# One transformer layer with differential attention, gated delta rule, FFN and PLE

A Trainium2 kernel in raw Bass, and a series of changes to it. Each change is traced through the code, then its result is given.

Weight chunks are loaded by the sync engine into `raw`, rounded into `whi` by the scalar engine or Pool, and subtracted by Pool into `wlo`; the tensor engine multiplies each chunk in three passes of high and low parts. `arrived`, `high_ready`, `low_ready`, `product_ready` and `bank_free` carry each chunk from stage to stage by its running number or, for `arrived` and `bank_free`, by its count within its slot or bank. A software-pipelined loop over heads interleaves attention for head `h + 1`, the chunked delta rule for head `h` and the projections for heads `h` to `h + 2`, with the scalar and vector engines passing intermediate tiles to and from PSUM. After the heads come the gated mix, the output projection, a three-part FFN and the PLE tail, which transposes each 128-column block and stores it. Every cross-engine order is a hand-written semaphore count.

## The inputs

The reference program's inputs, by name, type and shape:

~~~text
x: float32 [1, 512, 1024]
p: float32 [1, 1, 512, 256]
w_in: float32 [1, 1024, 9232]
attn_norm: float32 [1, 1024]
qnorm_a: float32 [1, 64]
knorm_a: float32 [1, 64]
lam_a: float32 [1, 4, 64]
subln_a: float32 [1, 128]
rel_bias: float32 [32, 8]
conv_b: float32 [1, 4, 3072]
a_log_b: float32 [1, 8]
dt_bias_b: float32 [1, 8]
onorm_b: float32 [1, 128]
w_br_a: float32 [1, 1024, 1024]
w_br_b: float32 [1, 1024, 1024]
w_out: float32 [1, 1024, 1024]
ffn_norm: float32 [1, 1024]
w_up: float32 [1, 1024, 5632]
conv_ff: float32 [1, 3, 5632]
conv_ff_bias: float32 [1, 5632]
w_down: float32 [1, 2816, 1024]
ple_norm: float32 [1, 1024]
w_ple_gate: float32 [1, 1024, 1024]
w_ple_proj: float32 [1, 256, 1024]
~~~

## The kernel

This version passes the check below. Parts that the changes do not touch are left out, as marked.

~~~python
import math
from contextlib import ExitStack
import numpy as np
import concourse.bass as bass
from concourse import mybir
F32 = mybir.dt.float32
F32R = mybir.dt.float32r
ALU = mybir.AluOpType
ACT = mybir.ActivationFunctionType
AX_X = mybir.AxisListType.X
P = 128
T = 512
NT = T // P
D = 1024
KD = D // P
H = 8
CH = 64
NC = T // CH
LEVELS = (1, 2, 4, 8, 16, 32)
FF = 2816
KF = FF // P
PLE = 256
KP = PLE // P
EPS = 1e-6
NEG = -1e30
LAM_INIT = 0.8 - 0.6 * math.exp(0.0)
COLS = {"qa": 0, "ka": D, "va": 2 * D, "qb": 3 * D, "kb": 4 * D, "vb": 5 * D, "zb": 6 * D,
        "ba": 7 * D, "g0": 7 * D + 16, "g1": 8 * D + 16}
C_ID, C_FLIP, C_CUM, C_HALF, C_ONES, C_MASK, C_LEVEL, C_HOT = 0, 1, 2, 3, 4, 5, 6, 12
CONST_COLS = C_HOT * P + 384
LINE = 384
PA_ATTN, PA_FFN, PA_PLE, PA_CONV, PA_QN, PA_KN, PA_SUB, PA_ON = 0, 8, 16, 24, 120, 121, 122, 123
PA_TAP = (128, 128 + 44, 256)
PA_FBIAS = 256 + 44
# ... lines 35 to 38 left out
    def put(n, a):
        c[:, n * P:(n + 1) * P] = a
# ... lines 41 to 73 left out
    def at(self, n, turn=0):
        turn, n = turn + n // len(self.slots), n % len(self.slots)
        s, b = self.slots[n], self.banks[n]
        return Chunk(turn * len(self.slots) + (self.first + n), s,
                     turn * self.slots.count(s) + (self.slot0.get(s, 0) + self.slots[:n].count(s) + 1),
                     b, turn * self.banks.count(b) + (self.bank0.get(b, 0) + self.banks[:n].count(b)))
TURN = ("qa", "ka", "zb", "qb", "kb", "vb", "va")
LEAD = ("qa", "ka", "qb", "kb", "vb", "va")
LATE = ("zb", "qb", "kb", "vb")
LAST = ("zb",)
AHEAD = {"qa": 2, "ka": 2, "va": 2, "qb": 1, "kb": 1, "vb": 1, "zb": 0}
# ... lines 85 to 104 left out
FFN_PARTS = (8, 8, 6)
FFN_FIRST = (0, 8, 16)
FFN_ORDER = (("up", 0), ("up", 1), ("down", 0), ("up", 2), ("down", 1), ("down", 2))
FFN_HALF = (0, 1, 0)
def build(nc, x, p, w_in, attn_norm, qnorm_a, knorm_a, lam_a, subln_a, rel_bias, conv_b, a_log_b,
# ... lines 110 to 113 left out
    with ctx:
        def sb(name, shape, dt=F32, stack=ctx):
            return stack.enter_context(nc.sbuf_tensor(name, shape, dt))
        sems = {}
        def sem(name):
            if name not in sems:
                sems[name] = ctx.enter_context(nc.semaphore(name))
            return sems[name]
# ... lines 122 to 129 left out
        def const(n):
            return sq[:, n * P:(n + 1) * P]
# ... lines 132 to 187 left out
        x1 = sb("x1", [P, KD, T], F32, ws)
        late = ExitStack()
        fa_hi = sb("fa_hi", [P, 16, T], F32R, late)
        fa_lo = sb("fa_lo", [P, 16, T], F32R, late)
        sqn = [sb(f"sqn{n}", [P, T], F32, late) for n in range(2)]
        rs = sb("rs", [P, T], F32, late)
        late.close()
        late = ExitStack()
        y_tok = sb("y_tok", [P, NT, D], F32, late)
        yg = sb("yg", [P, T], F32, late)
        yT = [sb(f"yT{n}", [P, T], F32, late) for n in range(2)]
        late.close()
        ws.close()
        bank = [ctx.enter_context(nc.psum_tensor(f"bank{b}", [P, T], F32)) for b in range(8)]
        def tiles(b):
            return bank[b][:, :].rearrange("p (t c) -> p t c", c=P)
        dram_line = nc.dram_tensor("bias_line", (H, LINE), F32, kind="Internal").ap()
        w_in0, w_up0, w_down0, gate0, proj0 = w_in[0], w_up[0], w_down[0], w_ple_gate[0], w_ple_proj[0]
        bra0, brb0, wout0 = w_br_a[0], w_br_b[0], w_out[0]
        ss0, rs0, lam_s, nlam, gq8, gsub, alexp = (sm[:, 0:4], sm[:, 4:8], sm[:, 8:10], sm[:, 10:11],
# ... lines 208 to 210 left out
        def gt(n):
            return gates[:, n, :, :]
        def gcols(n, h):
            return gates[:, n, :, bass.ds(h, 1)]
        def dyn(t, i):
            return t[:, bass.ds(i, 1), :].rearrange("p a t -> p (a t)")
        def col(n, i=None):
            return pt[:, n:n + 1] if i is None else pt[:, bass.ds(i + n, 1)]
        arrived = [sem(f"w_arrived{s}") for s in range(4)]
# ... lines 220 to 223 left out
        def _(sp):
            def load(c, w, col0, k=KD, row0=0):
                if not isinstance(c.number, int):
                    split = sp.to_reg(c.number - 2)
                    sp.wait_ge(sem("consts_in"), 16)
                    sp.wait_ge(low_ready, split)
                elif c.number > 2:
                    sp.wait_ge(low_ready, c.number - 2)
                src = w[row0:row0 + k * P, bass.ds(col0, P)].rearrange("(k p) n -> p k n", p=P)
                sp.dma_start(raw[c.slot][:, 0:k, :], src).then_inc(arrived[c.slot], 16)
            for t in range(NT):
                sp.dma_start(x_tok[:, t, :], x[0, t * P:(t + 1) * P, :]).then_inc(sem(f"x_in{t}"), 16)
                if t == 0:
                    sp.dma_start(sq[:, :], consts[:, 0:C_HOT * P]).then_inc(sem("consts_in"), 16)
            rows = [
                (0, PA_ATTN, attn_norm[0].rearrange("(r c) -> r c", c=P)),
# ... lines 240 to 287 left out
            for name, part in FFN_ORDER:
                if name == "up":
# ... lines 290 to 293 left out
                    if part == 0:
                        sp.wait_ge(product_ready, stream.up[0].first)
                        sp.dma_start(p_tok[:, :, :], p[0, 0].rearrange("(t q) c -> q t c", q=P)).then_inc(sem("p_in"), 16)
                else:
# ... lines 298 to 308 left out
            with sp.Fori(0, KD) as n:
                sp.wait_ge(sem("y_ready"), n + 1)
                sp.dma_start(out[0, :, bass.ds(n * P, P)].rearrange("(t p) c -> p t c", p=P),
                             y_tok[:, :, bass.ds(n * P, P)]).then_inc(sem("stored"), 16)
            sp.wait_ge(sem("stored"), 16 * KD)
        @block.gpsimd
        def _(pool):
            def split(c, k=KD):
                pool.wait_ge(high_ready, c.number + 1)
                pool.tensor_tensor(wlo[c.slot][:, 0:k, :], raw[c.slot][:, 0:k, :],
                                   whi[c.slot][:, 0:k, :].bitcast(F32), ALU.subtract).then_inc(low_ready, 1)
            def both(c):
                if isinstance(c.number, int):
                    come, multiplied = c.arrival * 16, c.number - 2
                else:
                    come, multiplied = pool.to_reg(c.arrival * 16), pool.to_reg(c.number - 2)
                    pool.wait_ge(sem("consts_in"), 16)
                pool.wait_ge(arrived[c.slot], come)
                pool.wait_ge(product_ready, multiplied)
                pool.tensor_copy(whi[c.slot][:, :, :], raw[c.slot][:, :, :]).then_inc(high_ready, 1)
                split(c)
            for c in [stream.ba.at(0)] + [stream.first.at(n) for n in range(3)] + [stream.lead.at(n) for n in range(3)]:
                split(c)
            for n in range(3, 6):
                both(stream.lead.at(n))
            with pool.Fori(0, H - 2) as h:
                for n in range(7):
                    both(stream.heads.at(n, h))
            for n in range(4):
                both(stream.late.at(n))
            both(stream.last.at(0))
            for n in range(3):
                both(stream.mix.at(n))
            split(stream.mix.at(3))
            with pool.Fori(1, KD) as n:
                for q in range(4):
                    split(stream.mix.at(q, n))
            segments = [(stream.out, [KD] * 4)]
            for name, part in FFN_ORDER:
                if name == "up":
                    segments.append((stream.up[part], [KD] * 4))
                else:
                    segments.append((stream.down[part], [FFN_PARTS[part]] * 4))
            segments.append((stream.ple, [KD, KP] * 2))
            for seg, ks in segments:
                with pool.Fori(0, seg.turns) as n:
                    for q in range(4):
                        split(seg.at(q, n), ks[q])
        @block.tensor
        def _(pe):
            for name in ("a_turned", "a_scores",):
                pe.sem_inc(sem(name), 1)
            def gemm(c, x_hi, x_lo, k=KD, x0=0, more=None, signal=True):
                pe.wait_ge(low_ready, c.number + 1)
                if not isinstance(c.uses, int) or c.uses > 0:
                    pe.wait_ge(bank_free[c.bank], c.uses)
                acc = bank[c.bank][:, :]
                for i in range(k):
                    for n, (w, xx) in enumerate(((whi, x_hi), (whi, x_lo), (wlo, x_hi))):
                        last = i == k - 1 and n == 2
                        mm = pe.matmul(acc, w[c.slot][:, i, :], xx[:, x0 + i, :],
                                       start=(i == 0 and n == 0), stop=last)
                    if i < k - 1:
                        yield
                if more is not None:
                    mm = more(acc)
                mm.then_inc(product_ready, 1)
                yield
            def run(*gens):
                for g in gens:
                    for _ in g:
                        pass
            class Fill:
                def __init__(self, *gens):
                    self.gens = list(gens)
# ... lines 384 to 391 left out
                def rest(self):
                    while self.gens:
                        self.step()
# ... lines 395 to 399 left out
            pe.transpose(bank[7][:, P:P + 88], prow[0:88, 1, :], ident[0:88, 0:88])
            pe.transpose(bank[7][:, 2 * P:2 * P + 88], prow[0:88, 2, :], ident[0:88, 0:88]).then_inc(sem("params_T"), 1)
            pe.matmul(bank[6][0:H, 0:LINE], tab[:, :], hot[:, :], start=True, stop=True).then_inc(sem("line_mm"), 1)
            for c in range(KD):
# ... lines 404 to 430 left out
            def qk_sum(h, n, c):
                pe.wait_ge(sem("a_sq"), h * 2 + (n + 1))
                pe.matmul(bank[c.bank][:, :], half, sqr[n][:, :], start=True, stop=True).then_inc(sem("a_sum"), 1)
            def v_turn(h):
                pe.wait_ge(sem("va_raw"), h + 1)
                pe.wait_ge(sem("oa_done"), h + 1)
                for t in range(NT):
                    mm = pe.transpose(bank[4][:, t * P:(t + 1) * P], va_raw[:, t * P:(t + 1) * P], ident)
                mm.then_inc(sem("va_T"), 1)
            qk_sum(0, 0, stream.first.at(0))
            qk_sum(0, 1, stream.first.at(1))
            pe.wait_ge(sem("bias_ready"), H // 2)
            def scores(h, i):
                if i == 0:
                    pe.wait_ge(sem("qka_ready"), h * 2 + 3)
                    if not isinstance(h, int) or h > 0:
                        pe.wait_ge(sem("b_r"), h * 2)
                else:
                    pe.wait_ge(sem("a_wT"), h * 4 + i)
                for j in range(2):
                    s = slice(64 * j, 64 * j + 64)
                    mm = pe.matmul(bank[3 + j][:, 0:(i + 1) * P], qa[s, i * P:(i + 1) * P],
                                   ka[s, 0:(i + 1) * P], start=True, stop=True)
                mm.then_inc(sem("a_scores"), 1)
            def turn_w(h, i):
                pe.wait_ge(sem("a_w"), h * 4 + (i + 1))
                for t in range(i + 1):
                    mm = pe.transpose(bank[3][:, t * P:(t + 1) * P], pr[0][:, t * P:(t + 1) * P], ident)
                mm.then_inc(sem("a_turned"), 1)
# ... lines 460 to 466 left out
            def b_sum(h, n):
                pe.wait_ge(sem("b_sq"), h * 2 + (n + 1))
                pe.wait_ge(sem("oa_done"), h + 2)
                pe.matmul(bank[3 + n][:, :], ones, sqb[n][:, :], start=True, stop=True).then_inc(sem("b_sum"), 1)
            def turn(h, at, fill, delta=True, attention=True, more_a=True):
                a = h + 1
                f = Fill(*fill)
# ... lines 474 to 580 left out
                    if delta:
                        pe.wait_ge(sem("state"), h * 9 + 9)
                    for t in range(NT):
                        mm = pe.transpose(tiles(7)[:, t, :], gcol[:, t, :], ident)
                    mm.then_inc(sem("g_rows"), 1)
                    b_sum(a, 1)
                if delta:
                    pe.wait_ge(sem("ob_sq"), h + 1)
                    pe.matmul(bank[5][:, :], ones, sqo[:, :], start=True, stop=True).then_inc(sem("ob_sum"), 1)
            F_ = (4, 6, 5, 2, 2, 2)
            def fill_of(seg, names, h=0):
                return [gemm(seg.at(n, h), hn_hi, hn_lo) for n in range(len(names))]
            def place(seg, names, h=0):
                return lambda name: seg.at(names.index(name), h)
            turn(-1, place(stream.lead, LEAD), fill_of(stream.lead, LEAD), delta=False)
            with pe.Fori(0, H - 2) as h:
                turn(h, place(stream.heads, TURN, h), fill_of(stream.heads, TURN, h))
            turn(H - 2, place(stream.late, LATE), fill_of(stream.late, LATE), more_a=False)
            turn(H - 1, None, [gemm(c, hn_hi, hn_lo) for c in (stream.last.at(0), stream.mix.at(0), stream.mix.at(1))],
# ... lines 600 to 611 left out
            def norm_sum(stage, c):
                pe.wait_ge(sem("n_sq"), stage * KD + c + 1)
                pe.matmul(bank[4][:, :], ones, (sqn, (s0, tn))[stage][c % 2][:, :], start=(c == 0),
                          stop=(c == KD - 1)).then_inc(sem("n_sum"), 1)
            for n in range(KD):
                c = stream.out.at(n % 4, n // 4)
                def residual(acc, n=n):
                    for t in range(NT):
                        mm = pe.matmul(acc[:, t * P:(t + 1) * P], x_back[:, t, n * P:(n + 1) * P], ident,
                                       start=False, stop=True, skip_group_check=True)
                    return mm
# ... lines 623 to 627 left out
            for name, part in FFN_ORDER:
                first_k, k = 8 * FFN_HALF[part], FFN_PARTS[part]
                if name == "up":
                    with pe.Fori(0, k // 2) as n:
                        for q in range(4):
                            run(gemm(stream.up[part].at(q, n), hn_hi, hn_lo))
                    if part == 0:
                        pe.wait_ge(sem("p_in"), 16)
                        for c in range(KP):
                            for t in range(NT):
                                mm = pe.transpose(tiles(5 + c)[:, t, :], p_tok[:, t, c * P:(c + 1) * P], ident)
                            mm.then_inc(sem("p_T"), 1)
                        pe.wait_ge(sem("p_split"), KP)
                else:
                    pe.wait_ge(sem("fa_lo"), FFN_FIRST[part] + k)
                    if part < 2:
                        with pe.Fori(0, KD // 4) as n:
                            for q in range(4):
                                run(gemm(stream.down[part].at(q, n), fa_hi, fa_lo, k, first_k))
                    else:
                        for n in range(KD):
                            run(gemm(stream.down[part].at(n), fa_hi, fa_lo, k, first_k))
                            if n > 0:
                                norm_sum(1, n - 1)
            norm_sum(1, KD - 1)
            pe.wait_ge(sem("n_split"), 2 * KD)
            def turn_y(c, q):
                pe.wait_ge(sem("yT"), c + 2)
                for t in range(NT):
                    mm = pe.transpose(tiles(5)[:, t, :], yT[q][:, t * P:(t + 1) * P], ident)
                mm.then_inc(sem("y_T"), 1)
            def ple(n, q):
                run(gemm(stream.ple.at(2 * q, n), hn_hi, hn_lo))
                run(gemm(stream.ple.at(2 * q + 1, n), p_hi, p_lo, KP))
            ple(0, 0)
            with pe.Fori(0, KD // 2 - 1) as n:
                for q in range(2):
                    ple(n, 1 + q)
                    turn_y(2 * n + q, q)
            ple(KD // 2 - 1, 1)
            turn_y(KD - 2, 0)
            turn_y(KD - 1, 1)
        @block.scalar
        def _(act):
            for name in ("a_exp",):
                act.sem_inc(sem(name), 1)
            def done(ins, name, value):
                ins.then_inc(sem(name) if isinstance(name, str) else name, 1)
                act.wait_ge(sem(name) if isinstance(name, str) else name, value)
            def rsqrt(dst, src, scale, names, value, eps=None):
                done(nc.scalar.activation(dst, src, ACT.Ln, bias=sm[:, 28:29], scale=scale), names[0], value)
                done(nc.scalar.activation(dst, dst, ACT.Exp, scale=-0.5), names[1], value)
            def high(c):
                act.wait_ge(arrived[c.slot], c.arrival * 16)
                if not isinstance(c.number, int) or c.number > 2:
                    act.wait_ge(product_ready, c.number - 2)
                done(nc.scalar.activation(whi[c.slot][:, :, :], raw[c.slot][:, :, :], ACT.Copy), high_ready, c.number + 1)
            act.preload_act_table_set("natural_log_exp_and_others")
# ... lines 686 to 700 left out
            def prep_qk(h, n, c):
                dst = (qa_raw, ka_raw)[n]
                act.wait_ge(product_ready, c.number + 1)
                act.wait_ge(sem("qka_ready"), h * 2 + 1)
                done(nc.scalar.activation(dst[:, :], bank[c.bank][:, :], ACT.Copy), "qka_raw", h * 2 + (n + 1))
                done(nc.scalar.activation(sqr[n][:, :], dst[:, :], ACT.Square), "a_sq", h * 2 + (n + 1))
            def prep_r(h, n, c):
                act.wait_ge(sem("a_sum"), h * 2 + (n + 1))
                done(nc.scalar.activation(sqr[n][:, :], bank[c.bank][:, :], ACT.Ln, bias=sm[:, 28:29], scale=1.0 / 64),
                     bank_free[c.bank], c.uses + 1)
                done(nc.scalar.activation(sqr[n][:, :], sqr[n][:, :], ACT.Exp, scale=-0.5), "a_r", h * 2 + (n + 1))
            def prep_v(h, c):
                act.wait_ge(product_ready, c.number + 1)
                done(nc.scalar.activation(va_raw[:, :], bank[c.bank][:, :], ACT.Copy), bank_free[c.bank], c.uses + 1)
                act.sem_inc(sem("va_raw"), 1)
            def v_copy(h):
                act.wait_ge(sem("va_T"), h + 1)
                done(nc.scalar.activation(va[:, :], bank[4][:, :], ACT.Copy), "va_ready", h + 1)
# ... lines 719 to 722 left out
            def plane(n):
                return gates[:, n, :, :].rearrange("p t h -> p (t h)")
# ... lines 725 to 739 left out
            def softmax(h, i):
                w = (i + 1) * P
                act.wait_ge(sem("a_nmax"), h * 4 + (i + 1))
                act.wait_ge(sem("a_turned"), h * 4 + i + 1)
                for j in range(2):
                    done(nc.scalar.activation(pr[j][:, 0:w], bank[3 + j][:, 0:w], ACT.Exp,
                                              bias=ast[:, 2 + j:3 + j], accum_out=ast[:, 4 + j:5 + j]),
                         "a_exp", h * 8 + (2 * i + j + 1) + 1)
            def keep_w(h, i):
                act.wait_ge(sem("a_turned"), h * 4 + (i + 1) + 1)
                done(nc.scalar.activation(wT[:, 0:i + 1, i * P:(i + 1) * P], tiles(3)[:, 0:i + 1, :], ACT.Copy),
                     "a_wT", h * 4 + (i + 1))
            def finish_sigmoid(h, n):
                done(nc.scalar.activation(silu[:, :], silu[:, :], ACT.Ln, bias=sm[:, 29:30]), "b_log", h * 4 + (n + 1))
                done(nc.scalar.activation(silu[:, :], silu[:, :], ACT.Exp, scale=-1.0), "b_sigmoid", h * 4 + (n + 1))
            def silu_exp(h, n):
                act.wait_ge(sem("b_conv"), h * 3 + (n + 1))
                done(nc.scalar.activation(silu[:, :], (qb, kb, vb)[n][:, :], ACT.Exp, scale=-1.0),
                     "b_exp", h * 3 + (n + 1))
                finish_sigmoid(h, n)
            def square_b(h, n):
                act.wait_ge(sem("b_silu"), h * 2 + (n + 1))
                done(nc.scalar.activation(sqb[n][:, :], (qb, kb)[n][:, :], ACT.Square), "b_sq", h * 2 + (n + 1))
            def turn(h, at, delta=True, attention=True, more_a=True):
                a = h + 1
                if delta:
                    act.wait_ge(sem("dec_arg"), h + 1)
                    done(nc.scalar.activation(dec[:, :, :], dec[:, :, :], ACT.Exp), "dec", h + 1)
                if attention:
                    softmax(a, 0)
                if more_a:
                    prep_qk(h + 2, 0, at("qa"))
                if attention:
                    keep_w(a, 0)
                if delta:
                    silu_exp(h, 2)
                if attention:
                    softmax(a, 1)
                if more_a:
                    prep_r(h + 2, 0, at("qa"))
                for n in range(1, 6):
                    if delta:
                        act.wait_ge(sem("level_u"), h * 5 + n)
                        done(nc.scalar.activation(ui[:, :, :], tiles(7), ACT.Copy), "ui", h * 5 + n)
                    if n == 1 and more_a:
                        prep_qk(h + 2, 1, at("ka"))
                    if n == 2:
                        if delta:
                            c = at("zb")
                            act.wait_ge(product_ready, c.number + 1)
                            act.wait_ge(sem("vb_ready"), h + 1)
                            act.wait_ge(sem("ob_done"), h + 1)
                            done(nc.scalar.activation(zb[:, :], bank[c.bank][:, :], ACT.Copy), "zb_raw", h + 1)
                            done(nc.scalar.activation(silu[:, :], bank[c.bank][:, :], ACT.Exp, scale=-1.0),
                                 bank_free[c.bank], c.uses + 1)
                            finish_sigmoid(h, 3)
                        if attention:
                            keep_w(a, 1)
                    if n == 3:
                        if attention:
                            softmax(a, 2)
                        if more_a:
                            prep_r(h + 2, 1, at("ka"))
                    if n == 4 and attention:
                        keep_w(a, 2)
                    if n == 5 and attention:
                        softmax(a, 3)
                if delta:
                    act.wait_ge(sem("w_mm"), h + 1)
                    done(nc.scalar.activation(wt_[:, :, :], tiles(5), ACT.Copy), "w_copied", h + 1)
                if attention:
                    keep_w(a, 3)
                    v_copy(a)
                    act.wait_ge(sem("a_out"), a + 1)
                    done(nc.scalar.activation(pr[1][:, :], bank[3][:, :], ACT.Square), "oa_sq", a + 1)
# ... lines 815 to 830 left out
                if delta:
                    act.wait_ge(sem("ob_sum"), h + 1)
                    rsqrt(sqo[:, :], bank[5][:, :], 1.0 / P, ("ob_sum_read", "ob_r"), h + 1)
            def b_r(h, n):
                act.wait_ge(sem("b_sum"), h * 2 + (n + 1))
                rsqrt(sqb[n][:, :], bank[3 + n][:, :], 1.0, ("b_ln", "b_r"), h * 2 + (n + 1))
            def place(seg, names, h=0):
                return lambda name: seg.at(names.index(name), h)
            turn(-1, place(stream.lead, LEAD), delta=False)
            with act.Fori(0, H - 2) as h:
                turn(h, place(stream.heads, TURN, h))
            turn(H - 2, place(stream.late, LATE), more_a=False)
            turn(H - 1, place(stream.last, LAST), attention=False, more_a=False)
            act.wait_ge(sem("ob_done"), H + 1)
            done(nc.scalar.activation(oa_hi[:, :, :], o_a[:, :, :], ACT.Copy), "o_high", 1)
            done(nc.scalar.activation(ob_hi[:, :, :], o_b[:, :, :], ACT.Copy), "o_high", 2)
            act.wait_ge(low_ready, stream.mix.at(3).number)
            with act.Fori(0, KD) as n:
                for q in range(2):
                    c = stream.mix.at(q, n)
                    act.wait_ge(product_ready, c.number + 1)
                    act.wait_ge(sem("mix_sum"), n + 1)
                    done(nc.scalar.activation(sg[q][:, :], bank[c.bank][:, :], ACT.Sigmoid), bank_free[c.bank], c.uses + 1)
                    high(stream.mix.at(q + 3, n))
                for q in range(2, 4):
                    high(stream.mix.at(q + 3, n))
            for n in range(KD):
                c = stream.out.at(n % 4, n // 4)
                act.wait_ge(product_ready, c.number + 1)
                src = bank[c.bank][:, :]
                done(nc.scalar.activation(x1[:, n, :], src, ACT.Copy), "x1_ready", n + 1)
# ... lines 862 to 865 left out
                if n == 0:
                    act.wait_ge(product_ready, stream.out.first)
                done(nc.scalar.activation(sqn[n % 2][:, :], src, ACT.Square), bank_free[c.bank], c.uses + 1)
                act.sem_inc(sem("n_sq"), 1)
                high(stream.out.at(n + 3))
            def norm_r(stage):
                act.wait_ge(sem("n_sum"), (stage + 1) * KD)
                rsqrt(rs[:, :], bank[4][:, :], 1.0 / D, ("n_ln", "n_r"), stage + 1)
# ... lines 874 to 892 left out
            norm_r(1)
            def ple_turn(n, ahead):
                for q in range(4):
                    if q < ahead:
                        high(stream.ple.at(q + 3, n))
                    if q % 2 == 0:
                        k = n * 2 + q // 2
                        act.wait_ge(sem("gate_scaled"), k + 1)
                        done(nc.scalar.activation(yg[:, :], yg[:, :], ACT.Sigmoid), "gate", k + 1)
# ... lines 902 to 905 left out
        def _(dve):
# ... lines 907 to 910 left out
            def done(ins, name, value):
                ins.then_inc(sem(name) if isinstance(name, str) else name, 1)
                dve.wait_ge(sem(name) if isinstance(name, str) else name, value)
            def link(ins):
                links[2] += 1
                ins.then_inc(sem("vector_step"), 1)
                dve.wait_ge(sem("vector_step"), links[0] + links[2])
            def section():
                links[0], links[2] = links[0] + links[2], 0
            def loop(turns, body):
                section()
                base = links[0]
                per = count_links(body)
                with dve.Fori(0, turns) as i:
                    links[0], links[2] = i * per + base, 0
                    body(i)
                assert links[2] == per, (links, per)
                links[0], links[2] = base + per * turns, 0
            V = nc.vector
# ... lines 930 to 983 left out
            def prep(h, n):
                dve.wait_ge(sem("a_r"), h * 2 + (n + 1))
                dve.wait_ge(sem("a_scores"), h * 4 + 1)
                done(V.scalar_tensor_tensor(out=(qa, ka)[n][:, :], in0=(qa_raw, ka_raw)[n][:, :],
                                            scalar=(gq8, pt[:, PA_KN:PA_KN + 1])[n], in1=sqr[n][:, :],
                                            op0=ALU.mult, op1=ALU.mult), "qka_ready", h * 2 + (n + 1) + 1)
# ... lines 990 to 999 left out
            def bias_of(h, near):
                return bias[:, bass.ds(h, 1), 256 - near:256].rearrange("p a b -> p (a b)")
# ... lines 1002 to 1009 left out
            def conv(h, n, c):
                y, src = (qb, kb, vb)[n], bank[c.bank]
                def tap(j):
                    return col(PA_CONV + 24 * j + 8 * n, h)
                def start():
                    dve.wait_ge(product_ready, c.number + 1)
                    link(V.tensor_scalar(y[:, :], src[:, :], tap(3), None, ALU.mult))
                def middle(j):
                    back = 3 - j
                    link(V.scalar_tensor_tensor(out=y[:, back:], in0=src[:, 0:T - back], scalar=tap(j),
                                                in1=y[:, back:], op0=ALU.mult, op1=ALU.add))
                def end():
                    done(V.scalar_tensor_tensor(out=y[:, 3:], in0=src[:, 0:T - 3], scalar=tap(0),
                                                in1=y[:, 3:], op0=ALU.mult, op1=ALU.add), bank_free[c.bank], c.uses + 1)
                    dve.sem_inc(sem("b_conv"), 1)
                return [start, lambda: middle(2), lambda: middle(1), end]
            def finish_silu(h, n):
                y = (qb, kb, vb)[n]
                def end():
                    dve.wait_ge(sem("b_sigmoid"), h * 4 + (n + 1))
                    done(V.tensor_tensor(y[:, :], y[:, :], silu[:, :], ALU.mult), *(
                        ("b_silu", h * 2 + (n + 1)) if n < 2 else ("vb_ready", h + 1)))
                return [end]
            def steps(*lists):
                for some in lists:
                    for step in some:
                        step()
            def flat(t):
                return t[:, :, :].rearrange("p t c -> p (t c)")
            def level_mask(n):
                return const(C_LEVEL + n).unsqueeze(1).to_broadcast([P, NT, P])
            def make_ct(h, n):
                done(V.tensor_tensor(ct[n % 2][:, :, :], lt[:, :, :], level_mask(n), ALU.mult), "ct", h * 6 + (n + 1))
# ... lines 1043 to 1058 left out
            def turn(h, at, vb_at, delta=True, attention=True, more_a=True):
# ... lines 1060 to 1086 left out
                    dve.wait_ge(sem("kb_T"), h + 1)
                    link(V.tensor_tensor(kbe[:, :, :], tiles(6), gcols(G_BEG, h).to_broadcast([P, NT, P]), ALU.mult))
                    link(V.tensor_tensor(kdec[:, :, :], tiles(6), gcols(G_KD, h).to_broadcast([P, NT, P]), ALU.mult))
                    dve.wait_ge(sem("vb_T"), h + 1)
                    done(V.tensor_tensor(vbt[:, :, :], tiles(5), gcols(G_BETA, h).to_broadcast([P, NT, P]), ALU.mult),
                         "turned_read", h + 1)
                side = []
                if attention:
                    q, k = conv(a, 0, at("qb")), conv(a, 1, at("kb"))
                    side = q + k[0:2] + g_steps(a) + finish_silu(a, 0) + k[2:] + finish_silu(a, 1)
                for n in range(1, 6):
                    if delta:
                        if n < 5:
                            make_ct(h, n + 1)
                            dve.wait_ge(sem("level_v"), h * 4 + n)
                            done(V.tensor_tensor(xi[:, :, :], xi[:, :, :], tiles(5), ALU.subtract), "xi", h * 5 + (n + 1))
                        dve.wait_ge(sem("level_vt"), h * 5 + n)
                        done(V.tensor_tensor(xt[:, :, :], xt[:, :, :], tiles(6), ALU.subtract), "xt", h * 6 + (n + 1))
                    if attention:
                        if n in (1, 3, 5):
                            combine(a, (n + 1) // 2)
                        else:
                            maxima(a, n // 2 + 1)
                    if n == 4 and delta:
                        dve.wait_ge(sem("b_sigmoid"), h * 4 + 4)
                        link(V.tensor_tensor(zb[:, :], zb[:, :], silu[:, :], ALU.mult))
                    if n == 4 and more_a:
                        prep(h + 2, 0)
                    if n == 2 and not delta:
                        for _ in range(4):
                            side.pop(0)()
                if delta:
                    done(V.memset(state[:, :], 0.0), "state", h * 9 + 1)
                    dve.wait_ge(sem("u_mm"), h + 1)
                    link(V.tensor_copy(flat(us), bank[7][:, :]))
                for c in range(NC):
                    t, r = c // 2, slice(64 * (c % 2), 64 * (c % 2) + 64)
                    if delta:
                        dve.wait_ge(sem("ws"), h * 8 + (c + 1))
# ... lines 1126 to 1132 left out
                                                    in1=bank[7][:, 0:P], op0=ALU.mult, op1=ALU.add),
                             "state", h * 9 + (c + 2))
                    if c == 1 and more_a:
                        prep(h + 2, 1)
                    if c == 4 and attention:
                        dve.wait_ge(sem("oa_r"), a + 1)
                        done(V.scalar_tensor_tensor(out=dyn(o_a, a),
                                                    in0=bank[3][:, :], scalar=gsub, in1=pr[1][:, :],
                                                    op0=ALU.mult, op1=ALU.mult), "oa_done", a + 2)
                    if c in (1, 2, 3, 5, 6) and side:
                        side.pop(0)()
                steps(side)
                if delta:
                    dve.wait_ge(sem("ob_sq"), h + 1)
                    link(V.scalar_tensor_tensor(out=dyn(o_b, h), in0=bank[6][:, :], scalar=col(PA_ON), in1=zb[:, :],
                                                op0=ALU.mult, op1=ALU.mult))
                if attention:
                    head_start(a)
                if delta:
                    dve.wait_ge(sem("ob_r"), h + 1)
                    done(V.tensor_tensor(dyn(o_b, h), dyn(o_b, h), sqo[:, :], ALU.mult), "ob_done", h + 2)
            def g_steps(h):
                def one(n, dst, g):
                    done(V.tensor_scalar(dst[:, :, :], gcols(g, h).to_broadcast([P, NT, P]), 1.0, None, ALU.mult),
                         "g_cols", h * 2 + (n + 1))
                return [lambda: one(0, gcol, G_CUM), lambda: one(1, bcol, G_BETA)]
            def count_links(body):
                return LINKS[body]
            def place(seg, names, h=0):
                return lambda name: seg.at(names.index(name), h)
            def head_turn(h):
                turn(h, place(stream.heads, TURN, h), stream.heads.at(TURN.index("vb"), h - 1))
# ... lines 1165 to 1167 left out
            LINKS = {head_turn: 48}
# ... lines 1169 to 1171 left out
            for n, (hi, lo, o) in enumerate(((oa_hi, oa_lo, o_a), (ob_hi, ob_lo, o_b))):
                dve.wait_ge(sem("o_high"), n + 1)
                done(V.tensor_tensor(lo[:, :, :], o[:, :, :], hi[:, :, :].bitcast(F32), ALU.subtract), "o_split", n + 1)
            def mix_turn(n):
                for q in range(2):
                    c = stream.mix.at(2 + q, n)
                    dve.wait_ge(product_ready, c.number + 1)
                    dve.wait_ge(bank_free[q], stream.mix.at(q, n).uses + 1)
                    done(V.tensor_tensor(sg[q][:, :], sg[q][:, :], bank[c.bank][:, :], ALU.mult), bank_free[c.bank], c.uses + 1)
                link(V.tensor_tensor(sg[0][:, :], sg[0][:, :], sg[1][:, :], ALU.add))
# ... lines 1182 to 1201 left out
                            def tap(j):
                                return col(PA_TAP[j] + q * KF, f)
# ... lines 1204 to 1221 left out
            for name, part in FFN_ORDER:
                if name == "up":
                    if part == 2:
                        dve.wait_ge(product_ready, stream.up[2].first)
                    loop(FFN_PARTS[part] // 2, up_turn(part))
                    if part == 0:
# ... lines 1228 to 1231 left out
                else:
                    def down_turn(n, part=part, downs=downs):
                        for q in range(4):
                            c = stream.down[part].at(q, n)
                            dve.wait_ge(product_ready, c.number + 1)
                            k = n * 4 + q
                            link(V.tensor_tensor(dyn(x1, k), dyn(x1, k), bank[c.bank][:, :], ALU.add))
# ... lines 1239 to 1243 left out
                    else:
                        for k in range(KD):
                            c = stream.down[part].at(k)
                            dve.wait_ge(product_ready, c.number + 1)
                            done(V.tensor_tensor(x1[:, k, :], x1[:, k, :], bank[c.bank][:, :], ALU.add),
                                 bank_free[c.bank], c.uses + 1)
                            gain = pt[:, PA_PLE + k:PA_PLE + k + 1]
                            link(V.tensor_scalar(hn_hi[:, k, :], x1[:, k, :], gain, None, ALU.mult))
                            done(V.scalar_tensor_tensor(out=hn_lo[:, k, :], in0=x1[:, k, :], scalar=gain,
                                                        in1=hn_hi[:, k, :].bitcast(F32), op0=ALU.mult,
                                                        op1=ALU.subtract), "n_split", KD + k + 1)
                            if k >= 2:
                                dve.wait_ge(sem("n_sum"), KD + k - 1)
                            done(V.tensor_tensor((s0, tn)[k % 2][:, :], x1[:, k, :], x1[:, k, :], ALU.mult),
                                 "n_sq", KD + k + 1)
            def gated(n, q):
                k = n * 2 + q
                g, c = stream.ple.at(2 * q, n), stream.ple.at(2 * q + 1, n)
                dve.wait_ge(product_ready, g.number + 1)
                done(V.tensor_tensor(yg[:, :], bank[g.bank][:, :], rs[:, :], ALU.mult), bank_free[g.bank], g.uses + 1)
                dve.sem_inc(sem("gate_scaled"), 1)
                if not isinstance(k, int) or k > 0:
                    turned_y(k - 1)
                y = yT[q % 2]
                dve.wait_ge(sem("gate"), k + 1)
                dve.wait_ge(product_ready, c.number + 1)
                done(V.tensor_tensor(y[:, :], yg[:, :], bank[c.bank][:, :], ALU.mult), bank_free[c.bank], c.uses + 1)
                done(V.tensor_tensor(y[:, :], y[:, :], dyn(x1, k), ALU.add), "yT", k + 2)
            def turned_y(k):
                dve.wait_ge(sem("y_T"), k + 1)
                done(V.tensor_scalar(y_tok[:, :, bass.ds(k * P, P)], tiles(5), 1.0, None, ALU.mult), "y_ready", k + 1)
            def ple_turn(n):
                gated(n, 1)
                gated(n, 2)
            dve.wait_ge(sem("n_r"), 2)
            gated(0, 0)
            LINKS[ple_turn] = 0
            loop(KD // 2 - 1, ple_turn)
            gated(KD // 2 - 1, 1)
            turned_y(KD - 1)
_INS = ["x", "p", "w_in", "attn_norm", "qnorm_a", "knorm_a", "lam_a", "subln_a", "rel_bias", "conv_b",
        "a_log_b", "dt_bias_b", "onorm_b", "w_br_a", "w_br_b", "w_out", "ffn_norm", "w_up", "conv_ff",
        "conv_ff_bias", "w_down", "ple_norm", "w_ple_gate", "w_ple_proj"]
def kernel(**inputs):
    import concourse.bacc as bacc
    from concourse.bass_utils import run_bass_kernel_spmd
    nc = bacc.Bacc("TRN2", target_bir_lowering=False, num_devices=1)
    arrays = {f"in_{name}": np.ascontiguousarray(inputs[name]) for name in _INS}
    arrays["in_consts"] = constants()
    args = [nc.dram_tensor(n, a.shape, mybir.dt.from_np(a.dtype), kind="ExternalInput").ap()
            for n, a in arrays.items()]
    args.append(nc.dram_tensor("out_0", (1, T, D), F32, kind="ExternalOutput").ap())
# ... lines 1296 to 1299 left out
~~~

## The check

Each version is built for the chip and then run in the instruction-level simulator with its race detector on. The run must end, and the outputs must be finite and agree with the reference within bounds. A version can fail by a data race (a PSUM bank conflict among them), a semaphore race, a deadlock, NaN or inf, wrong values, a read of memory that it has not written, or a refusal by the build. The simulator fills memory that was never written with NaN and refuses most reads of bytes that still belong to an earlier tile.

## Change 1, to the kernel above

~~~diff
--- before.py
+++ after.py
@@ -318,13 +318,9 @@
                 pool.tensor_tensor(wlo[c.slot][:, 0:k, :], raw[c.slot][:, 0:k, :],
                                    whi[c.slot][:, 0:k, :].bitcast(F32), ALU.subtract).then_inc(low_ready, 1)
             def both(c):
-                if isinstance(c.number, int):
-                    come, multiplied = c.arrival * 16, c.number - 2
-                else:
-                    come, multiplied = pool.to_reg(c.arrival * 16), pool.to_reg(c.number - 2)
-                    pool.wait_ge(sem("consts_in"), 16)
-                pool.wait_ge(arrived[c.slot], come)
-                pool.wait_ge(product_ready, multiplied)
+                pool.wait_ge(arrived[c.slot], c.arrival * 16)
+                if not isinstance(c.number, int) or c.number > 2:
+                    pool.wait_ge(product_ready, c.number - 2)
                 pool.tensor_copy(whi[c.slot][:, :, :], raw[c.slot][:, :, :]).then_inc(high_ready, 1)
                 split(c)
             for c in [stream.ba.at(0)] + [stream.first.at(n) for n in range(3)] + [stream.lead.at(n) for n in range(3)]:
~~~

In Pool's `both`, the explicit `to_reg` values and the `consts_in` wait go, and the `arrived` and `product_ready` waits take the chunk's expressions directly, the latter only past chunk 2. Two things are to be checked: whether `wait_ge` on loop-dependent expressions waits for the same counts as the registers did, and whether nothing Pool does in `both` relies on `consts_in` for its order.

`both` used to put `c.arrival * 16` and `c.number - 2` into registers for a loop chunk and now hands the same two expressions to `wait_ge`. An expression in the loop index is lowered to register arithmetic, and the scalar engine's `high` already waits that way for `stream.mix.at(q + 3, n)` inside its own loop. Pool splits seven chunks before `stream.lead.at(3)`, so that chunk has number 7: the guard `c.number > 2` holds for it and every later integer chunk, and loop chunks take the `not isinstance` arm. In the heads loop the number is 10 + 7h + n, so the wait is for 8 + 7h + n, the count that the register held.

`consts_in` gets its 16 from the one DMA into `sq`. `both` and `split` read `raw` and `whi` and write `whi` and `wlo`; they never touch `sq`. `arrived` orders the data in `raw`, `product_ready` the reuse of `whi` and `wlo`, and `high_ready` the subtract. No access in `both` loses its order.

Verdict: it passes the check.

Result: the version passed the check.

## Change 2, on top of change 1

~~~diff
--- before.py
+++ after.py
@@ -194,8 +194,7 @@
         late.close()
         late = ExitStack()
         y_tok = sb("y_tok", [P, NT, D], F32, late)
-        yg = sb("yg", [P, T], F32, late)
-        yT = [sb(f"yT{n}", [P, T], F32, late) for n in range(2)]
+        yg, yT = sb("yg", [P, T], F32, late), sb("yT", [P, T], F32, late)
         late.close()
         ws.close()
         bank = [ctx.enter_context(nc.psum_tensor(f"bank{b}", [P, T], F32)) for b in range(8)]
@@ -439,8 +438,7 @@
             def scores(h, i):
                 if i == 0:
                     pe.wait_ge(sem("qka_ready"), h * 2 + 3)
-                    if not isinstance(h, int) or h > 0:
-                        pe.wait_ge(sem("b_r"), h * 2)
+                    pe.wait_ge(sem("b_r"), h * 2)
                 else:
                     pe.wait_ge(sem("a_wT"), h * 4 + i)
                 for j in range(2):
@@ -583,7 +581,7 @@
                 if delta:
                     pe.wait_ge(sem("ob_sq"), h + 1)
                     pe.matmul(bank[5][:, :], ones, sqo[:, :], start=True, stop=True).then_inc(sem("ob_sum"), 1)
-            F_ = (4, 6, 5, 2, 2, 2)
+            F_ = (8, 6, 5, 2, 2, 0)
             def fill_of(seg, names, h=0):
                 return [gemm(seg.at(n, h), hn_hi, hn_lo) for n in range(len(names))]
             def place(seg, names, h=0):
@@ -647,22 +645,18 @@
                                 norm_sum(1, n - 1)
             norm_sum(1, KD - 1)
             pe.wait_ge(sem("n_split"), 2 * KD)
-            def turn_y(c, q):
+            def turn_y(c):
                 pe.wait_ge(sem("yT"), c + 2)
                 for t in range(NT):
-                    mm = pe.transpose(tiles(5)[:, t, :], yT[q][:, t * P:(t + 1) * P], ident)
+                    mm = pe.transpose(tiles(5)[:, t, :], yT[:, t * P:(t + 1) * P], ident)
                 mm.then_inc(sem("y_T"), 1)
-            def ple(n, q):
-                run(gemm(stream.ple.at(2 * q, n), hn_hi, hn_lo))
-                run(gemm(stream.ple.at(2 * q + 1, n), p_hi, p_lo, KP))
-            ple(0, 0)
-            with pe.Fori(0, KD // 2 - 1) as n:
-                for q in range(2):
-                    ple(n, 1 + q)
-                    turn_y(2 * n + q, q)
-            ple(KD // 2 - 1, 1)
-            turn_y(KD - 2, 0)
-            turn_y(KD - 1, 1)
+            with pe.Fori(0, KD // 2) as n:
+                for q in range(4):
+                    if q % 2 == 0:
+                        run(gemm(stream.ple.at(q, n), hn_hi, hn_lo))
+                    else:
+                        run(gemm(stream.ple.at(q, n), p_hi, p_lo, KP))
+                        turn_y(2 * n + q // 2)
         @block.scalar
         def _(act):
             for name in ("a_exp",):
@@ -791,14 +785,11 @@
                             finish_sigmoid(h, 3)
                         if attention:
                             keep_w(a, 1)
-                    if n == 3:
-                        if attention:
                             softmax(a, 2)
-                        if more_a:
-                            prep_r(h + 2, 1, at("ka"))
+                    if n == 3 and more_a:
+                        prep_r(h + 2, 1, at("ka"))
                     if n == 4 and attention:
                         keep_w(a, 2)
-                    if n == 5 and attention:
                         softmax(a, 3)
                 if delta:
                     act.wait_ge(sem("w_mm"), h + 1)
@@ -840,7 +831,6 @@
             act.wait_ge(sem("ob_done"), H + 1)
             done(nc.scalar.activation(oa_hi[:, :, :], o_a[:, :, :], ACT.Copy), "o_high", 1)
             done(nc.scalar.activation(ob_hi[:, :, :], o_b[:, :, :], ACT.Copy), "o_high", 2)
-            act.wait_ge(low_ready, stream.mix.at(3).number)
             with act.Fori(0, KD) as n:
                 for q in range(2):
                     c = stream.mix.at(q, n)
@@ -1252,31 +1242,22 @@
                                 dve.wait_ge(sem("n_sum"), KD + k - 1)
                             done(V.tensor_tensor((s0, tn)[k % 2][:, :], x1[:, k, :], x1[:, k, :], ALU.mult),
                                  "n_sq", KD + k + 1)
-            def gated(n, q):
-                k = n * 2 + q
-                g, c = stream.ple.at(2 * q, n), stream.ple.at(2 * q + 1, n)
-                dve.wait_ge(product_ready, g.number + 1)
-                done(V.tensor_tensor(yg[:, :], bank[g.bank][:, :], rs[:, :], ALU.mult), bank_free[g.bank], g.uses + 1)
-                dve.sem_inc(sem("gate_scaled"), 1)
-                if not isinstance(k, int) or k > 0:
-                    turned_y(k - 1)
-                y = yT[q % 2]
-                dve.wait_ge(sem("gate"), k + 1)
-                dve.wait_ge(product_ready, c.number + 1)
-                done(V.tensor_tensor(y[:, :], yg[:, :], bank[c.bank][:, :], ALU.mult), bank_free[c.bank], c.uses + 1)
-                done(V.tensor_tensor(y[:, :], y[:, :], dyn(x1, k), ALU.add), "yT", k + 2)
-            def turned_y(k):
-                dve.wait_ge(sem("y_T"), k + 1)
-                done(V.tensor_scalar(y_tok[:, :, bass.ds(k * P, P)], tiles(5), 1.0, None, ALU.mult), "y_ready", k + 1)
             def ple_turn(n):
-                gated(n, 1)
-                gated(n, 2)
+                for q in range(2):
+                    k = n * 2 + q
+                    g, c = stream.ple.at(2 * q, n), stream.ple.at(2 * q + 1, n)
+                    dve.wait_ge(product_ready, g.number + 1)
+                    done(V.tensor_tensor(yg[:, :], bank[g.bank][:, :], rs[:, :], ALU.mult), bank_free[g.bank], g.uses + 1)
+                    dve.sem_inc(sem("gate_scaled"), 1)
+                    dve.wait_ge(sem("gate"), k + 1)
+                    dve.wait_ge(product_ready, c.number + 1)
+                    done(V.tensor_tensor(yT[:, :], yg[:, :], bank[c.bank][:, :], ALU.mult), bank_free[c.bank], c.uses + 1)
+                    done(V.tensor_tensor(yT[:, :], yT[:, :], dyn(x1, k), ALU.add), "yT", k + 2)
+                    dve.wait_ge(sem("y_T"), k + 1)
+                    done(V.tensor_scalar(y_tok[:, :, bass.ds(k * P, P)], tiles(5), 1.0, None, ALU.mult), "y_ready", k + 1)
             dve.wait_ge(sem("n_r"), 2)
-            gated(0, 0)
             LINKS[ple_turn] = 0
-            loop(KD // 2 - 1, ple_turn)
-            gated(KD // 2 - 1, 1)
-            turned_y(KD - 1)
+            loop(KD // 2, ple_turn)
 _INS = ["x", "p", "w_in", "attn_norm", "qnorm_a", "knorm_a", "lam_a", "subln_a", "rel_bias", "conv_b",
         "a_log_b", "dt_bias_b", "onorm_b", "w_br_a", "w_br_b", "w_out", "ffn_norm", "w_up", "conv_ff",
         "conv_ff_bias", "w_down", "ple_norm", "w_ple_gate", "w_ple_proj"]
~~~

The PLE tail becomes one plain loop with a single `yT`, `softmax` calls and `F_` fills move earlier, and the scalar engine's `low_ready` wait before the mix loop goes. Two things are to be checked: whether Pool's `high_ready` increments through `stream.mix.at(2)` are still ordered before the scalar engine's first one in that loop, and whether `yT` is transposed before its next write.

Pool raises `high_ready` in `both` and waits for `c.number + 1` in `split`. Numbered from 0, one `ba`, 3 `first`, 6 `lead`, 42 `heads`, 4 `late` and one `last` make 57 chunks, so `stream.mix.at(2)` is chunk 59 and its `split` waits for 60. The scalar engine's first `high` in the loop is for chunk 60. Ahead of it stand `mix_sum` >= 1, which the vector engine's `mix_turn(0)`, needing this loop's `sg`, cannot raise, `product_ready` >= 58, which proves only chunks up to 57 multiplied, and the arrival of chunk 60, whose load waited for `low_ready` >= 58. `ob_done` adds nothing for chunk 59: the last tensor-engine `turn` is filled only up to `stream.mix.at(1)`, chunk 58.

So the scalar engine can add its one while `high_ready` is 59 and Pool's copy of chunk 59 is in flight. Pool's wait for 60 can then pass on the wrong increment, a semaphore race.

Each vector-engine pass reaches `dve.wait_ge(sem("y_T"), k + 1)`, raised by the last transpose of block k, before the next pass writes `yT`, so that place holds.

Verdict: it fails with a semaphore race.

Result: the version failed with a semaphore race.

~~~text
SemaphoreRace: Activation (I-4550) increments semaphore 104:w_high from 60 to 61 and is not ordered after Pool (I-758)'s wait for it >= 60, which can be met by Pool (I-756) (incremented it to 60) and also by this update: on hardware the wait may pass after either.
~~~

## Change 3, to the kernel above

~~~diff
--- before.py
+++ after.py
@@ -795,14 +795,11 @@
                             finish_sigmoid(h, 3)
                         if attention:
                             keep_w(a, 1)
-                    if n == 3:
-                        if attention:
                             softmax(a, 2)
-                        if more_a:
-                            prep_r(h + 2, 1, at("ka"))
+                    if n == 3 and more_a:
+                        prep_r(h + 2, 1, at("ka"))
                     if n == 4 and attention:
                         keep_w(a, 2)
-                    if n == 5 and attention:
                         softmax(a, 3)
                 if delta:
                     act.wait_ge(sem("w_mm"), h + 1)
@@ -844,7 +841,6 @@
             act.wait_ge(sem("ob_done"), H + 1)
             done(nc.scalar.activation(oa_hi[:, :, :], o_a[:, :, :], ACT.Copy), "o_high", 1)
             done(nc.scalar.activation(ob_hi[:, :, :], o_b[:, :, :], ACT.Copy), "o_high", 2)
-            act.wait_ge(low_ready, stream.mix.at(3).number)
             with act.Fori(0, KD) as n:
                 for q in range(2):
                     c = stream.mix.at(q, n)
~~~

In the scalar engine's `turn`, `softmax(a, 2)` and `softmax(a, 3)` each move one step earlier, and the `low_ready` wait ahead of the mix loop is removed. Two things are to be checked: whether `a_nmax` for each moved `softmax` can be reached before the next `ui` copy, and whether the scalar engine's first `high_ready` increment in the mix loop is still ordered after Pool's for `stream.mix.at(2)`.

On the vector engine `maxima(a, n // 2 + 1)` is called for index 2 at n = 2 and for index 3 at n = 4, the steps to which the two `softmax` calls move. `scores(a, 2)` waits for `a_wT` >= 4a + 2, which `keep_w(a, 1)` raises directly before the moved call, and `keep_w(a, 2)` does the same for index 3. The level waits printed ahead of that `maxima` call are for levels up to n, whose `ui` copy the scalar engine makes before the moved call, so nothing printed breaks here.

`stream.mix.at(2)` is chunk 59: 57 chunks precede the mix. Pool's copy of it raises `high_ready` to 60, and its `split` waits for 60. The removed line held the scalar engine until `low_ready` was 60, after that wait. Now, past a `mix_sum` wait that the vector engine's `mix_turn(0)`, needing this loop's `sg`, cannot meet, `high(stream.mix.at(3, 0))` itself waits only for `product_ready` >= 58 and the arrival of chunk 60, whose load waited for `low_ready` >= 58. Both can be true before chunk 59 is copied.

With `high_ready` at 59, either Pool's copy or the scalar engine's copy can supply the sixtieth count. Pool's wait no longer identifies its own copy: a semaphore race.

Verdict: it fails with a semaphore race.

Result: the version failed with a semaphore race.

~~~text
SemaphoreRace: Activation (I-4638) increments semaphore 104:w_high from 60 to 61 and is not ordered after Pool (I-765)'s wait for it >= 60, which can be met by Pool (I-763) (incremented it to 60) and also by this update: on hardware the wait may pass after either.
~~~
